# A change to a kernel

A Trainium2 kernel in raw Bass. Each change is traced through the code before it is run; then its result is given, and at the end why.

## The inputs

From the reference program:

~~~python
D_MODEL = 1024
BATCH = 1
SEQ = 512
DEPTH = 1
D_MIX = D_MODEL
HEAD_DIM = 64
ATTN_WIDTH = D_MIX // 2
CONV_WIDTH = D_MIX - ATTN_WIDTH
N_HEADS = ATTN_WIDTH // HEAD_DIM
N_KV_HEADS = 2
GQA_GROUP = N_HEADS // N_KV_HEADS
KV_WIDTH = N_KV_HEADS * HEAD_DIM
N_CONV_GROUPS = CONV_WIDTH // HEAD_DIM
WINDOW = 128
CONV_K = 3
IN_WIDTH = ATTN_WIDTH + 2 * KV_WIDTH + 3 * CONV_WIDTH
N_KEYS = 128
N_EXPERTS = N_KEYS * N_KEYS
PEER_HEADS = 8
PEER_TOPK = 16
D_KEY = 256
D_HALF = D_KEY // 2
PEER_CHUNK = 128
EPS = 1e-6
NEG = -1e30
GRID_W = 64
F32 = jnp.float32
HY_WIDTH = D_MODEL // 4
NA_HEAD_DIM = 64
NA_WIDTH = D_MODEL // 2
NA_HEADS = NA_WIDTH // NA_HEAD_DIM
POOL_WIDTH = D_MODEL // 4
POOL_WINDOWS = (2, 4, 8, 16)
POOL_GROUPS = len(POOL_WINDOWS)
POOL_GROUP_DIM = POOL_WIDTH // POOL_GROUPS
IN_WIDTH_2 = 3 * HY_WIDTH + 3 * NA_WIDTH + POOL_WIDTH
SHORT_CONV = 3
FILTER_EMB = 33
FILTER_BANDS = (FILTER_EMB - 1) // 2
FILTER_HIDDEN = 64
DECAY_FAST = 0.3
DECAY_SLOW = 1.5
def setup_inputs(seed=0):
    out = dict(first_inputs(seed))
    for name, value in second_inputs(seed + 1).items():
        if name != "x":
            out[name + "_2"] = value
    return out
def setup_inputs(seed=0):
    import zlib
    import numpy as np
    out = dict(_drawn_inputs(seed))
    spreads = {}
    factors = {'attn_sinks': 64.0,
     'attn_out_g': 3.065,
     'conv_out_g': 3.553,
     'norm2_g': 2.739,
     'norm1_g_2': 2.71,
     'hy_short_b_2': 2.717,
     'hy_f_b1_2': 3.338,
     'hy_f_b2_2': 3.04,
     'hy_f_freq_2': 5.482,
     'na_rpb_2': 7.916,
     'mix_norm_g_2': 3.263,
     'norm2_g_2': 4.824,
     'final_g_2': 8.749}
    for name, (base, spread) in spreads.items():
        noise = np.random.default_rng([zlib.crc32(name.encode()), seed]).standard_normal(out[name].shape)
        drawn = base * np.exp(spread * noise) if base else spread * noise
        out[name] = __import__('jax').numpy.asarray(drawn.astype(out[name].dtype))
    for name, factor in factors.items():
        out[name] = (out[name] * factor).astype(out[name].dtype)
    return out
~~~

## The kernel

This version passes the check below. Parts that the changes do not touch are left out, as marked.

~~~python
from contextlib import ExitStack
import concourse.bass as bass
import numpy as np
from concourse import mybir
F32 = mybir.dt.float32
U32 = mybir.dt.uint32
F32R = mybir.dt.float32r
ALU = mybir.AluOpType
ACT = mybir.ActivationFunctionType
AX = mybir.AxisListType
P = 128
T = 512
NT = T // P
D = 1024
KD = D // P
DH = 64
NH = 8
BANK = 512
# ... lines 19 to 32 left out
NPAIR = NE // 2
class Steps:
    def __init__(self, eng, sem, base=0):
        self.eng, self.sem, self.base, self.n = eng, sem, base, 0
# ... lines 37 to 46 left out
        for sem in self.sems:
            self.nc.gpsimd.sem_clear(sem)
            self.nc.release_semaphore(sem)
    def sb(self, name, shape, dt=F32):
        return self.enter_context(self.nc.sbuf_tensor(f"{self.name}_{name}", shape, dt))
    def ps(self, name, shape, dt=F32):
        return self.enter_context(self.nc.psum_tensor(f"{self.name}_{name}", shape, dt))
    def sem(self, name):
        self.sems.append(self.nc.alloc_semaphore(f"{self.name}_{name}"))
        return self.sems[-1]
# ... lines 57 to 60 left out
def rows(vector_dram, n):
    return vector_dram.partition_broadcast(n)
def weight_tiles(w_dram):
    return w_dram.rearrange("(k p) n -> p k n", p=P)
def norm_phase(nc, name, ident, x, g_dram, width=D, groups=1, scale=None, shift=None,
# ... lines 66 to 68 left out
    with Scope(nc, name) as s:
# ... lines 70 to 79 left out
        g_loaded, squared, sq_summed, mean_ready, root_ready = (s.sem(n) for n in (
# ... lines 81 to 89 left out
        with nc.Block() as block:
            @block.sync
            def _(sp):
                sp.dma_start(g_rows[:], rows(g_dram, P)).then_inc(g_loaded, 16)
                if out_dram is not None:
                    for t in range(NT):
                        sp.wait_ge(h_ready, t + 1)
                        sp.dma_start(out_dram[t * P:(t + 1) * P, :], h[:, t, :]).then_inc(stored, 16)
                    sp.wait_ge(stored, 16 * NT)
            @block.scalar
            def _(act):
                for t in range(NT):
                    if t >= 2:
                        act.wait_ge(squared if groups == 1 else sq_summed, t - 1)
                    nc.scalar.activation(square[:, t % 2, :], x[:, t, :], ACT.Square,
                                         accum_out=mean[:, t:t + 1] if groups == 1 else None).then_inc(squared, 1)
                act.wait_ge(mean_ready, 1)
                nc.scalar.activation(root[:], mean[:], ACT.Sqrt).then_inc(root_ready, 1)
                if to_t is not None:
                    for b in range(NT * n_banks):
                        act.wait_ge(turn_done, b + 1)
                        split_hi(nc.scalar, part_of(b, 0), turned[:, b, 0:per_bank, :]).then_inc(hi_ready, 1)
            @block.vector
            def _(dve):
                step = Steps(dve, dve_step)
                g = g_rows
                if scale is not None:
                    dve.wait_ge(g_loaded, 16)
# ... lines 118 to 134 left out
                dve.wait_ge(g_loaded, 16)
# ... lines 136 to 158 left out
            def _(pe):
                if to_t is None:
                    return
                for b in range(NT * n_banks):
                    t, half = b // n_banks, b % n_banks
                    pe.wait_ge(h_ready, t + 1)
                    for j in range(per_bank):
                        c = half * per_bank + j
                        last = nc.tensor.transpose(turned[:, b, j, :], h_of(t)[:, c * P:(c + 1) * P], ident[:])
                    last.then_inc(turn_done, 1)
# ... lines 169 to 189 left out
            def _(sp):
                for p, (n, h) in enumerate(pieces):
                    if p >= RAW:
                        sp.wait_ge(lo_ready, p - RAW + 1)
                    for to, src in chunks[n][0](raw[:, p % RAW], slice(h * TILES, (h + 1) * TILES)):
                        sp.dma_start(to, src).then_inc(loaded[p % RAW], 16)
                    if p == 0:
                        for to, src in extra_loads:
                            sp.dma_start(to, src).then_inc(extra, 16)
            @block.tensor
            def _(pe):
                for p, (n, h) in enumerate(pieces):
                    pe.wait_ge(lo_ready, p + 1)
                    if h == 0 and n >= 2:
                        for sem, on_act in ((dve_taken, False), (act_taken, True)):
                            if taken_by[on_act][n - 2]:
                                pe.wait_ge(sem, taken_by[on_act][n - 2])
                    w = split[:, p % SPLIT]
                    for o, (m, cols, operands, _, _) in enumerate(chunks[n][1]):
                        for k in range(TILES):
                            for i, (w_part, part) in enumerate(((0, 0), (0, 1), (1, 0))):
                                a, b = operands(w[:, w_part, k], part, h * TILES + k)
                                last = nc.tensor.matmul(
                                    banks[0:m, 4 * (n % 2) + o, 0:cols], a, b,
                                    start=(h == 0 and k == 0 and i == 0),
                                    stop=(h == PARTS - 1 and k == TILES - 1 and i == 2))
                    last.then_inc(piece_done, 1)
# ... lines 217 to 230 left out
            def _(act):
                def split_piece(p):
                    act.wait_ge(loaded[p % RAW], need[p])
                    if p >= SPLIT:
                        act.wait_ge(piece_done, p - SPLIT + 1)
                    cols = chunks[pieces[p][0]][2]
                    split_hi(nc.scalar, split[:, p % SPLIT, 0, :, cols], raw[:, p % RAW, :, cols]).then_inc(hi_ready, 1)
                run(act, nc.scalar, True, act_taken, Steps(act, act_step), split_piece)
            @block.vector
            def _(dve):
                def split_piece(p):
                    dve.wait_ge(hi_ready, p + 1)
                    cols = chunks[pieces[p][0]][2]
                    split_lo(nc.vector, split[:, p % SPLIT, 1, :, cols], raw[:, p % RAW, :, cols],
                             split[:, p % SPLIT, 0, :, cols]).then_inc(lo_ready, 1)
                run(dve, nc.vector, False, dve_taken, Steps(dve, dve_step), split_piece)
# ... lines 247 to 273 left out
            def _(act):
                for j, job in enumerate(jobs):
                    for m, (tile, _, _) in enumerate(job):
                        nc.scalar.activation(square[:, j, m, :], tile, ACT.Square).then_inc(squared, 1)
                for j in range(n):
                    act.wait_ge(mean_ready, j + 1)
                    nc.scalar.activation(root[:, j, :], mean[:, j, :], ACT.Sqrt).then_inc(root_ready, 1)
                for m, (_, _, _, c) in enumerate(flat):
                    act.wait_ge(normed_ready, m + 1)
                    split_hi(nc.scalar, to_t[:, 0, c, :], normed[:, m, :]).then_inc(hi_ready, 1)
            @block.tensor
            def _(pe):
                done = 0
                for j, job in enumerate(jobs):
                    for m in range(len(job)):
                        done += 1
                        pe.wait_ge(squared, done)
                        last = nc.tensor.matmul(sum_ps[:, j, :], ones_of, square[:, j, m, :],
                                                start=(m == 0), stop=(m == len(job) - 1))
                    last.then_inc(summed, 1)
            @block.vector
            def _(dve):
                step = Steps(dve, dve_step)
                for j in range(n):
                    dve.wait_ge(summed, j + 1)
                    nc.vector.tensor_scalar(mean[:, j, :], sum_ps[:, j, :], 1.0 / width, EPS, ALU.mult,
                                            ALU.add).then_inc(mean_ready, 1)
                for j in range(n):
                    dve.wait_ge(root_ready, j + 1)
                    step(nc.vector.reciprocal(rstd[:, j, :], root[:, j, :]))
                    for m, (of, tile, gain, c) in enumerate(flat):
                        if of == j:
                            nc.vector.scalar_tensor_tensor(
                                out=normed[:, m, :], in0=tile, scalar=gain, in1=rstd[:, j, :],
                                op0=ALU.mult, op1=ALU.mult).then_inc(normed_ready, 1)
                for m, (_, _, _, c) in enumerate(flat):
                    dve.wait_ge(hi_ready, m + 1)
                    split_lo(nc.vector, to_t[:, 1, c, :], normed[:, m, :], to_t[:, 0, c, :])
def first_projection(nc, A, h_t, feat, values, raw):
# ... lines 313 to 316 left out
    with Scope(nc, "in1b") as s:
        bias = s.sb("bias", [P, 18])
# ... lines 319 to 350 left out
            def _(dve):
                nc.vector.tensor_tensor(values[:], values[:],
                                        v_bias[:].unsqueeze(1).to_broadcast([P, NT, P]), ALU.add)
def out_projection(nc, name, w_dram, mix_t, x, bias_dram=None, gate=None):
    w = weight_tiles(w_dram)
    with Scope(nc, name + "b") as s:
        b_rows = s.sb("b_rows", [P, D])
# ... lines 358 to 386 left out
            def _(sp):
                for half in range(2):
                    sp.dma_start(keys_t[:, half::2, :], A[f"keys_t{half + 1}"]).then_inc(loaded, 16)
            @block.tensor
            def _(pe):
                pe.wait_ge(loaded, 32)
                for g in range(4 * NT):
                    t, b = g // 4, g % 4
                    if g >= 8:
                        pe.wait_ge(dve_copied if g % 2 else act_copied, (g - 8) // 2 + 1)
                    for j in range(4):
                        last = nc.tensor.matmul(score_ps[:, g % 8, j, :], query_t[:, 4 * b + j, t * P:(t + 1) * P],
                                                keys_t[:, 4 * b + j, :], start=True, stop=True)
                    last.then_inc(scored, 1)
# ... lines 401 to 405 left out
            def _(act):
                copies(act, nc.scalar.copy, 0, act_copied)
            @block.vector
            def _(dve):
                copies(dve, nc.vector.tensor_copy, 1, dve_copied)
# ... lines 411 to 413 left out
        self.nc, self.A, self.h_t, self.dots_dram = nc, A, h_t, dots_dram
# ... lines 415 to 482 left out
            def _(sp):
                for turn in range(2, n_turns):
                    sp.wait_ge(coef_ready, 2 * (turn - 1))
                    values.load_dots(sp, turn, dots_dram)
                    if turn % 2 == 0:
                        values.load_weights(sp, turn // 2, weight_dram)
                    sp.wait_ge(v_lo, turn - 1)
                    values.load_rows(sp, turn)
            @block.scalar
            def _(act):
                def split(turn, b, i):
                    act.wait_ge(v_loaded[b], i * 16 + 16)
                    act.wait_ge(summed, turn + 1)
                    split_hi(nc.scalar, v[:, b, 0], v_raw[:, b]).then_inc(v_hi, 1)
                    act.wait_ge(coef_ready, turn * 2 + 2)
                    split_hi(nc.scalar, coef_split[:, b, 0], coef[:, b]).then_inc(coef_hi, 1)
                turns(act, split)
            @block.gpsimd
            def _(pool):
                for c in range(P):
                    sparse.gather(pool, c)
# ... lines 504 to 571 left out
HY, NA, PW = 256, 512, 256
# ... lines 573 to 599 left out
        self.A = A
# ... lines 601 to 618 left out
def moe_phase(nc, A, ident, x, h_row, h_dram, rows_stored, logit_t, rstd, pieces, out):
    KF = FF // P
    UNITS = pieces.UNITS
    with Scope(nc, "moe") as s:
# ... lines 623 to 641 left out
        gate = s.sb("gate", [P, NPAIR])
# ... lines 643 to 673 left out
        with nc.Block() as block:
            @block.sync
            def _(sp):
                for n in range(pieces.EARLY, pieces.ring):
                    pieces.load(sp, n)
                sp.dma_start(iota[:], rows(A["iota512"], P)).then_inc(iota_loaded, 16)
                sp.dma_start(g_rows[:], rows(A["final_g_2"], P)).then_inc(g_loaded, 16)
                for n in range(pieces.ring, 2 * UNITS * NPAIR):
                    sp.wait_ge(used, (n - pieces.ring) // 2 + 1)
                    pieces.load(sp, n)
                for t in range(NT):
                    sp.wait_ge(row_ready, t + 1)
                    sp.dma_start(out[t * P:(t + 1) * P, :], x[:, t, :]).then_inc(stored, 16)
                sp.wait_ge(stored, 16 * NT)
            @block.gpsimd
            def _(pool):
                pool.wait_ge(rows_stored, 16 * NT)
                pool.wait_ge(token_ready, 1)
                for i in range(NPAIR):
                    if i >= 2:
                        pool.wait_ge(xs_turned, 2 * (i - 1))
                    nc.gpsimd.indirect_dma_start(
                        out=xs(i), out_offset=None, in_=h_dram,
                        in_offset=bass.IndirectOffsetOnAxis(ap=token_u[:, i:i + 1], axis=0)).then_inc(gathered[i], 16)
# ... lines 698 to 838 left out
            def _(dve):
                step = Steps(dve, dve_step)
                def choose():
# ... lines 842 to 864 left out
                    nc.vector.tensor_copy(gate[:], list_ps[:, NPAIR:2 * NPAIR]).then_inc(gate_ready, 1)
# ... lines 866 to 899 left out
                dve.wait_ge(g_loaded, 16)
# ... lines 901 to 910 left out
        self.eng, self.sem, self.n = eng, sem, 0
# ... lines 912 to 922 left out
        self.rows = s.sb(f"{name}_rows", [P, self.NR, D])
# ... lines 924 to 933 left out
def peer_first_phase(nc, A, ident, dots, shared, score, choice, h_row, expert, slot_coef, weight_dram, gathered, values):
# ... lines 935 to 942 left out
    with Scope(nc, "peer") as s:
# ... lines 944 to 970 left out
        (iota_loaded, order, shift_ready, exp_ready, expert_ready, choice_ready, turned, choice_turned, hot1_ready,
         hot2_ready, gated, product_done, staged, h_ready, slot_gelu_ready) = (s.sem(x) for x in (
# ... lines 973 to 982 left out
        with nc.Block() as block:
            @block.sync
            def _(sp):
                sp.dma_start(iota[:], rows(A["iota"], P)).then_inc(iota_loaded, 16)
# ... lines 987 to 1016 left out
            def _(pool):
                dots.credits(pool, "gpsimd")
                with pool.Fori(0, LOOPS) as i:
                    for j in range(LOOP):
                        dots.split_pool(pool, i * LOOP + j, i, j)
                for r in range(LOOPS * LOOP - FIRST, LEFT):
                    dots.split_pool(pool, FIRST + r, (FIRST + r) // LOOP, (FIRST + r) % LOOP)
                    if r == -1:
                        pool.wait_ge(expert_ready, 1)
                        for c in range(sparse.NR):
                            sparse.gather(pool, c)
                    for c in slots_of(r):
                        if c >= sparse.NR:
                            sparse.gather(pool, c)
            @block.tensor
            def _(pe):
# ... lines 1033 to 1036 left out
                for r in range(LOOPS * LOOP - FIRST, LEFT):
# ... lines 1038 to 1045 left out
                    if n is not None:
                        pe.wait_ge(hot2_ready, n + 1)
                        pe.wait_ge(gated, n + 1)
# ... lines 1049 to 1055 left out
            def _(act):
# ... lines 1057 to 1064 left out
                def gate_set(n):
# ... lines 1066 to 1069 left out
                    last.then_inc(gated, 1)
# ... lines 1071 to 1178 left out
class Attention:
    OUT = 2
    def __init__(self, nc, s, ident, units, q_of, k_of, v_of, bias_of, o_of, keys_max, sinks=None, minus_sinks=None,
                 bias_wait=None):
        self.nc, self.ident, self.units, self.n = nc, ident, units, len(units)
# ... lines 1184 to 1201 left out
    def pe_step(self, pe, i):
# ... lines 1203 to 1218 left out
        if i >= 3:
# ... lines 1220 to 1223 left out
            values = self.v_of(*self.units[j])
# ... lines 1225 to 1228 left out
    def act_step(self, act, i):
# ... lines 1230 to 1237 left out
        if i < self.n:
# ... lines 1239 to 1242 left out
            nc.scalar.activation(self.expd[:, i % 3, 0:kw], self.biased[:, i % 3, 0:kw], ACT.Exp, scale=-1.0,
                                 bias=self.minus_top[:, i:i + 1],
                                 accum_out=self.total[:, i:i + 1]).then_inc(self.exp_ready, 1)
            if self.sinks is not None:
                nc.scalar.activation(self.sink_exp[:, i:i + 1], self.sinks(*self.units[i]), ACT.Exp,
                                     bias=self.minus_top[:, i:i + 1]).then_inc(self.sink_ready, 1)
# ... lines 1249 to 1274 left out
def opening_phase(nc, A, ident, x, ada, to_t, ones, loads, ada_dram, spec_dram):
# ... lines 1276 to 1278 left out
    with Scope(nc, "open") as s:
# ... lines 1280 to 1322 left out
        with nc.Block() as block:
            @block.sync
            def _(sp):
# ... lines 1326 to 1338 left out
                sp.dma_start(b_row[0:P:32, :], A["b_ada"][0:4 * BANK].rearrange("(j n) -> j n", j=4)).then_inc(b_loaded, 16)
                sp.dma_start(x[:], A["x"][0].rearrange("(t p) d -> p t d", p=P)).then_inc(x_loaded, 16)
                sp.dma_start(decay[:], A["decay"].rearrange("(t p) c -> p t c", p=P)).then_inc(decay_loaded, 16)
                sp.dma_start(g_rows[:], rows(A["norm1_g"], P)).then_inc(g_loaded, 16)
# ... lines 1343 to 1390 left out
            def _(act):
# ... lines 1392 to 1398 left out
                act.dma_start(ada_dram[0], row[0:P:32, :]).then_inc(row_stored, 16)
# ... lines 1400 to 1402 left out
                act.dma_start(ada[:, 0:2, :].rearrange("p i d -> p (i d)"),
                              rows(ada_dram[0].rearrange("j n -> (j n)"), P)).then_inc(ada_loaded, 16)
# ... lines 1405 to 1419 left out
            def _(dve):
# ... lines 1421 to 1436 left out
                dve.wait_ge(b_loaded, 16)
# ... lines 1438 to 1449 left out
                nc.vector.tensor_scalar(mean[:], mean[:], 1.0 / D, EPS, ALU.mult, ALU.add).then_inc(mean_ready, 1)
                dve.wait_ge(ada_loaded, 16)
                dve.wait_ge(g_loaded, 16)
                step(nc.vector.scalar_tensor_tensor(out=gain[:], in0=ada[:, 1, :], scalar=1.0, in1=g_rows[:],
# ... lines 1454 to 1460 left out
                for t in range(NT):
                    step(nc.vector.scalar_tensor_tensor(out=h[:, t, :], in0=x[:, t, :], scalar=rstd[:, t:t + 1],
                                                        in1=gain[:], op0=ALU.mult, op1=ALU.mult))
                    nc.vector.tensor_tensor(h[:, t, :], h[:, t, :], ada[:, 0, :], ALU.add).then_inc(h_ready, 1)
# ... lines 1465 to 1471 stand in the diff
    with Scope(nc, "att1") as s:
        mask = s.sb("mask", [P, 2 * P])
# ... lines 1474 to 1477 left out
        att = Attention(
            nc, s, ident, [(n, h) for n in range(NT) for h in range(NH)],
            q_of=lambda n, h: feat[part(h), h // 2, n * P:(n + 1) * P],
            k_of=lambda n, h: feat[part(h), 4 + h // 4, max(n - 1, 0) * P:(n + 1) * P],
            v_of=lambda n, h: [values[:, c, 64 * (h // 4):64 * (h // 4) + 64] for c in range(max(n - 1, 0), n + 1)],
            bias_of=lambda n, h: mask[:, P:2 * P] if n == 0 else mask[:],
            o_of=lambda n, h: attn[:, n, DH * h:DH * h + DH], keys_max=2 * P,
            sinks=lambda n, h: sinks[:, h:h + 1], minus_sinks=lambda n, h: minus_sinks[:, h:h + 1])
# ... lines 1486 to 1492 stand in the diff
        slots = w_raw[:].rearrange("p (a b) n -> p a (b n)", a=SLOTS)
        conv_y = s.sb("conv_y", [P, 4, T])
# ... lines 1495 to 1498 left out
        b_rows = s.sb("b_rows", [P, 2, BANK])
# ... lines 1500 to 1503 left out
        loaded = [s.sem(f"loaded{i}") for i in range(SLOTS)]
        (mask_loaded, taps_loaded, c_loaded, b_zeroed, b_loaded, minus_ready, silu_ready, wide_ready, used, row_ready,
# ... lines 1506 to 1511 stand in the diff
             "conv_hi", "tile_squared", "tile_summed", "tile_mean", "tile_root", "tile_inv", "tile_normed", "tile_hi"))
        def pieces_of(i):
# ... lines 1514 to 1516 left out
        def part_t(hl, t):
            return mix_t[:, hl, 0:4, t * P:(t + 1) * P]
        with nc.Block() as block:
            @block.sync
            def _(sp):
                sp.dma_start(mask[:], A["window_mask"]).then_inc(mask_loaded, 16)
                sp.dma_start(sinks[:], rows(A["attn_sinks"], P)).then_inc(mask_loaded, 16)
# ... lines 1524 to 1526 left out
                for r in range(2):
                    sp.dma_start(b_rows[0:P:32, r, :],
                                 A["b_ada"][4 * BANK * (r + 1):4 * BANK * (r + 2)].rearrange("(j n) -> j n", j=4)
                                 ).then_inc(b_loaded, 16)
                def spread(r):
                    sp.wait_ge(row_ready, r + 1)
                    sp.dma_start(ada_dram[r + 1], row[0:P:32, r, :]).then_inc(row_stored, 16)
                    sp.wait_ge(row_stored, 16 * (r + 1))
                    for i, to in enumerate((ada[:, 2, :], ada[:, 3, :]) if r == 0 else (ada[:, 4, :], gate2[:])):
                        sp.dma_start(to, rows(ada_dram[r + 1, 2 * i:2 * i + 2].rearrange("j n -> (j n)"), P)
                                     ).then_inc(ada_loaded, 16)
                for p in range(PIECES):
                    if p >= SLOTS:
                        sp.wait_ge(used, p - SLOTS + 1)
                    r, k = p // KD, p % KD
                    sp.dma_start(slots[:, p % SLOTS], w[:, k, 4 * BANK * (r + 1):4 * BANK * (r + 2)]
# ... lines 1543 to 1548 stand in the diff
                    sp.dma_start(w_raw[:, 2 * j:2 * j + 2], weight_tiles(A["w_out"])[:, 2 * j:2 * j + 2, :]).then_inc(w_loaded, 16)
                spread(1)
                sp.wait_ge(ada_loaded, 64)
                sp.wait_ge(w_loaded, 16 * (2 + SLOTS))
            @block.gpsimd
            def _(pool):
                step = Steps(pool, pool_step)
                step(nc.gpsimd.memset(z[:, :, 0:2], 0.0))
                step(nc.gpsimd.tensor_tensor(z[:, :, 2:T + 2], feat[:, 10:14, :], feat[:, 14:18, :], ALU.mult))
                pool.wait_ge(taps_loaded, 16)
                for j in range(3):
                    step(nc.gpsimd.tensor_tensor(conv_y[:] if j == 0 else term[:], z[:, :, j:j + T],
                                                 taps[:, :, j:j + 1].to_broadcast([P, 4, T]), ALU.mult))
                    if j > 0:
                        step(nc.gpsimd.tensor_tensor(conv_y[:], conv_y[:], term[:], ALU.add))
                nc.gpsimd.tensor_tensor(conv_y[:], conv_y[:], feat[:, 6:10, :], ALU.mult).then_inc(conv_done, 1)
                pool.wait_ge(conv_done, 1)
                for c in range(4):
                    pool.wait_ge(conv_inv, c + 1)
                    nc.gpsimd.tensor_tensor(conv_y[:, c, :], conv_y[:, c, :], conv_rstd[:, c, :],
                                            ALU.mult).then_inc(conv_normed, 1)
                    if c >= 1:
                        pool.wait_ge(conv_hi, c)
# ... lines 1572 to 1577 stand in the diff
                    att.pe_step(pe, i)
                    for p in pieces_of(i):
                        if p == 0:
# ... lines 1581 to 1588 left out
                    if i in CONV_STEPS:
# ... lines 1590 to 1594 left out
                        nc.tensor.matmul(side_ps, halves[:], conv_square[:, c % 2, :], start=True,
                                         stop=True).then_inc(side_done, 1)
                    if i in TURN_STEPS:
# ... lines 1598 to 1600 left out
                        for j in range(4):
                            last = nc.tensor.transpose(side_turned[:, j, :], attn[:, t, j * P:(j + 1) * P], ident[:])
                        last.then_inc(side_done, 1)
            @block.scalar
            def _(act):
# ... lines 1606 to 1610 left out
                for i in range(att.steps):
                    att.act_step(act, i)
                    if i in (12, 20, 28):
# ... lines 1614 to 1617 left out
                        nc.scalar.activation(head_square[:], attn[:, t, :], ACT.Square).then_inc(tile_squared, 1)
                    if i + 1 in CONV_STEPS:
                        c = CONV_STEPS.index(i + 1)
                        act.wait_ge(conv_done, 1)
                        if c >= 2:
                            act.wait_ge(side_done, c - 1)
                        nc.scalar.activation(conv_square[:, c % 2, :], conv_y[:, c, :], ACT.Square).then_inc(conv_squared, 1)
                    if i == ROOTS:
# ... lines 1626 to 1628 left out
                        nc.scalar.activation(conv_rstd[:], conv_rstd[:], ACT.Sqrt).then_inc(conv_root, 1)
                    if ROOTS + 2 <= i < ROOTS + 6:
                        c = i - ROOTS - 2
                        act.wait_ge(conv_normed, c + 1)
                        split_hi(nc.scalar, mix_t[:, 0, 4 + c, :], conv_y[:, c, :]).then_inc(conv_hi, 1)
# ... lines 1634 to 1641 left out
            def _(dve):
                nc.vector.memset(b_rows[:], 0.0).then_inc(b_zeroed, 1)
# ... lines 1644 to 1646 left out
                for i in range(att.steps):
                    att.dve_step(dve, i)
                    for r in range(2):
                        if i == 1 + max(j for j in range(att.steps) if KD * (r + 1) - 1 in pieces_of(j)):
                            dve.wait_ge(used, KD * (r + 1))
                            dve.wait_ge(b_loaded, 32)
                            dve.wait_ge(b_zeroed, 1)
                            nc.vector.tensor_tensor(row[:, r, :], ada_ps[:, r, :], b_rows[:, r, :], ALU.add).then_inc(row_ready, 1)
# ... lines 1655 to 1667 left out
                    if ROOTS + 1 <= i < ROOTS + 5:
                        c = i - ROOTS - 1
                        dve.wait_ge(conv_root, 1)
                        nc.vector.reciprocal(conv_rstd[:, c, :], conv_rstd[:, c, :]).then_inc(conv_inv, 1)
                    if i in (23, 25, 33):
# ... lines 1673 to 1676 left out
                        scale_heads(nc.vector, attn[:, t, :], head_rstd[:, heads(t)]).then_inc(tile_normed, 1)
# ... lines 1678 to 1691 left out
def second_mixer(nc, A, ident, h_t, qk, values, attn, hy_y, pool_y, spec_dram):
# ... lines 1693 to 1702 left out
    with Scope(nc, "mix2") as s:
# ... lines 1704 to 1708 left out
        att = Attention(
# ... lines 1710 to 1714 left out
            o_of=lambda t, h: attn[:, t, DH * h:DH * h + DH], keys_max=T, bias_wait=table_wait)
        raw = s.sb("raw", [P, 3 * KD * P])
        split = s.sb("split", [P, 2, 2, KD, P], F32R)
        feat = s.sb("feat", [P, 2, T])
# ... lines 1719 to 1755 left out
        with nc.Block() as block:
            @block.sync
            def _(sp):
# ... lines 1759 to 1770 left out
                for g, half in enumerate(group_rows):
                    sp.dma_start(inv[half, g // 2, :], rows(A["pool_inv"][g], 64)).then_inc(pool_loaded, 16)
# ... lines 1773 to 1952 left out
def logits_phase(nc, A, ident, x, h_row, h_dram, rows_stored, logit_t, rstd, pieces):
    COPIES = P // NE
    with Scope(nc, "ro") as s:
        acts = s.sb("acts", [P, 2, KD, T], F32R)
# ... lines 1957 to 1959 left out
        gain_col = s.sb("gain_col", [P, KD])
# ... lines 1961 to 1973 left out
        with nc.Block() as block:
            @block.sync
            def _(sp):
                sp.dma_start(w[:], weight_tiles(A["w_router_2"][0])).then_inc(w_loaded, 16)
                sp.dma_start(gain_col[:], A["router_gain_col"]).then_inc(w_loaded, 16)
                sp.dma_start(g_rows[:], rows(A["norm2_g_2"][0], P)).then_inc(g_loaded, 16)
                for n in range(pieces.EARLY):
                    pieces.load(sp, n)
                for t in range(NT):
                    sp.wait_ge(row_ready, t + 1)
                    sp.dma_start(h_dram[t * P:(t + 1) * P, :], h_row[:, t, :]).then_inc(rows_stored, 16)
            @block.tensor
            def _(pe):
                for b in range(2 * NT):
                    for j in range(4):
                        c = 4 * (b % 2) + j
                        last = nc.tensor.transpose(bank(b)[:, j, :], x[:, b // 2, c * P:(c + 1) * P], ident[:])
                    last.then_inc(turned, 1)
                pe.wait_ge(w_lo, 1)
                pe.wait_ge(lo_ready, 2 * NT)
                for k in range(KD):
                    for i, (h_part, w_part) in enumerate(((0, 0), (0, 1), (1, 0))):
                        last = nc.tensor.matmul(banks[:, 0, :], w_split[:, w_part, k, :], acts[:, h_part, k, :],
                                                start=(k == 0 and i == 0), stop=(k == KD - 1 and i == 2))
                last.then_inc(logits_done, 1)
            @block.scalar
            def _(act):
                for b in range(2 * NT):
                    act.wait_ge(turned, b + 1)
                    split_hi(nc.scalar, part_of(b, 0), bank(b)).then_inc(hi_ready, 1)
                    if b == 4:
                        act.wait_ge(w_scaled, 1)
                        split_hi(nc.scalar, w_split[:, 0].rearrange("p k (r e) -> p k r e", r=COPIES),
                                 w_gain[:].unsqueeze(2).to_broadcast([P, KD, COPIES, NE])).then_inc(w_hi, 1)
# ... lines 2008 to 2017 left out
            def _(dve):
                step = Steps(dve, dve_step)
                for b in range(2 * NT):
                    if b == 2:
                        dve.wait_ge(w_loaded, 32)
                        nc.vector.tensor_tensor(w_gain[:], w[:], gain_col[:].unsqueeze(2).to_broadcast([P, KD, NE]),
# ... lines 2024 to 2026 left out
                    if b == 5:
                        dve.wait_ge(w_hi, 1)
                        split_lo(nc.vector, w_split[:, 1].rearrange("p k (r e) -> p k r e", r=COPIES),
                                 w_gain[:].unsqueeze(2).to_broadcast([P, KD, COPIES, NE]),
                                 w_split[:, 0].rearrange("p k (r e) -> p k r e", r=COPIES)).then_inc(w_lo, 1)
                dve.wait_ge(squared, NT)
                nc.vector.tensor_scalar(mean[:], mean[:], 1.0 / D, EPS, ALU.mult, ALU.add).then_inc(mean_ready, 1)
                dve.wait_ge(root_ready, 1)
                step(nc.vector.reciprocal(rstd[:], root[:]))
                dve.wait_ge(g_loaded, 16)
# ... lines 2037 to 2039 left out
class ValueRows:
    def __init__(self, nc, s, A, shared):
        self.A = A
# ... lines 2043 to 2047 left out
        self.raw = room(4 * D).rearrange("p (b a d) -> p b a d", b=2, a=2)
# ... lines 2049 to 2066 left out
    return eng.tensor_tensor(heads_, heads_, factors.unsqueeze(2).to_broadcast([P, NH, DH]), ALU.mult)
def first_out_phase(nc, A, ident, x, attn, mix_t, w_raw, gain_col, gate, scale, shift, h_row):
    LAST = NT - 1
# ... lines 2070 to 2076 stand in the diff
        part = s.sb("part", [P, 2, HALF])
        head_mean = s.sb("head_mean", [P, NH])
        head_root = s.sb("head_root", [P, NH])
        head_rstd = s.sb("head_rstd", [P, NH])
        half_sum = s.sb("half_sum", [P, 2, NT])
        mean = s.sb("mean", [P, NT])
        root = s.sb("root", [P, NT])
        rstd = s.sb("rstd", [P, NT])
# ... lines 2085 to 2093 stand in the diff
             "done", "scaled", "x_ready", "gain_ready", "squared", "mean_ready", "root_ready", "inv_ready", "row_scaled",
             "h_ready", "turned", "hi_ready", "lo_ready", "mean_step"))
        def cols(half):
            return slice(half * HALF, (half + 1) * HALF)
        def h_of(t):
            return h_row[:] if t == 0 else h[:, t % 2, :]
        def part_t(hl, t, half):
            return mix_t[:, hl, 4 * half:4 * half + 4, t * P:(t + 1) * P]
# ... lines 2102 to 2116 stand in the diff
                    g = 2 * t + half
                    if g >= 4:
                        pe.wait_ge(scaled, g - 3)
                    if t == LAST:
                        pe.wait_ge(last_lo, 1)
                    for k in range(KD):
                        if t == 0:
                            pe.wait_ge(w_lo, KD * half + k + 1)
                        for i, (m_part, w_part) in enumerate(((0, 0), (0, 1), (1, 0))):
                            last = nc.tensor.matmul(out_ps[:, g % 4, :], mix_t[:, m_part, k, t * P:(t + 1) * P],
# ... lines 2127 to 2129 left out
                def turn(t):
                    for half in range(2):
# ... lines 2132 to 2134 left out
                        for j in range(4):
                            c = 4 * half + j
                            last = nc.tensor.transpose(turn_ps[:, half, j, :], h_of(t)[:, c * P:(c + 1) * P], ident[:])
# ... lines 2138 to 2140 left out
                for j in range(4):
                    last = nc.tensor.transpose(last_ps[:, j, :], attn[:, LAST, j * P:(j + 1) * P], ident[:])
# ... lines 2143 to 2150 left out
            def _(act):
                def weights(k, half):
                    nc.scalar.activation(w[:, 0, k, cols(half)], w_raw[:, k, cols(half)], ACT.Copy,
                                         scale=gain_col[:, k:k + 1]).then_inc(w_hi, 1)
# ... lines 2155 to 2166 left out
                nc.scalar.activation(part[:, 0, :], attn[:, LAST, :], ACT.Square).then_inc(last_squared, 1)
                weights(0, 0)
                weights(1, 0)
                act.wait_ge(last_mean, 1)
                nc.scalar.activation(head_root[:], head_mean[:], ACT.Sqrt).then_inc(last_root, 1)
# ... lines 2172 to 2184 left out
            def _(dve):
                step = Steps(dve, mean_step)
                def weights(k, half):
                    n = KD * half + k
                    dve.wait_ge(w_hi, n + 1)
                    nc.vector.scalar_tensor_tensor(out=w[:, 1, k, cols(half)], in0=w_raw[:, k, cols(half)],
                                                   scalar=gain_col[:, k:k + 1], in1=w[:, 0, k, cols(half)].bitcast(F32),
                                                   op0=ALU.mult, op1=ALU.subtract).then_inc(w_lo, 1)
                def add(t, half):
                    g = 2 * t + half
                    dve.wait_ge(done, g + 1)
                    if g == 0:
                        dve.wait_ge(last_summed, 1)
                    if g >= 2:
                        dve.wait_ge(x_ready, g - 1)
# ... lines 2200 to 2206 stand in the diff
                    dve.wait_ge(squared, 2 * t + 2)
                    step(nc.vector.tensor_tensor(mean[:, t:t + 1], half_sum[:, 0, t:t + 1], half_sum[:, 1, t:t + 1], ALU.add))
                    nc.vector.tensor_scalar(mean[:, t:t + 1], mean[:, t:t + 1], 1.0 / D, EPS, ALU.mult,
# ... lines 2210 to 2227 left out
                dve.wait_ge(last_squared, 1)
                nc.vector.tensor_reduce(head_mean[:], part[:, 0, :].rearrange("p (g w) -> p g w", g=NH), AX.X,
                                        ALU.add).then_inc(last_summed, 1)
                dve.wait_ge(last_summed, 1)
                nc.vector.tensor_scalar(head_mean[:], head_mean[:], 1.0 / DH, EPS, ALU.mult, ALU.add).then_inc(last_mean, 1)
                weights(0, 0)
                weights(1, 0)
                dve.wait_ge(last_root, 1)
                nc.vector.reciprocal(head_rstd[:], head_root[:]).then_inc(last_inv, 1)
                dve.wait_ge(last_inv, 1)
                scale_heads(nc.vector, attn[:, LAST, :], head_rstd[:]).then_inc(last_normed, 1)
# ... lines 2239 to 2245 left out
                dve.wait_ge(g_loaded, 16)
# ... lines 2247 to 2257 left out
def program(nc, A, out, taps=None):
# ... lines 2259 to 2265 left out
                    def _(sp):
                        sp.dma_start(taps[name], buf[:].bitcast(F32)).then_inc(done, 16)
                        sp.wait_ge(done, 16)
    h_dram = nc.dram_tensor("h_rows", (T, D), F32, kind="Internal").ap()
    ada_dram = nc.dram_tensor("ada_rows", (3, 4, BANK), F32, kind="Internal").ap()
# ... lines 2271 to 2273 left out
    with Scope(nc, "all") as g:
        x = g.sb("x", [P, NT, D])
        ident = g.sb("ident", [P, P])
        halves = g.sb("halves", [P, P])
        ones = g.sb("ones", [P, P])
        u_gathered, v_gathered = ([g.sem(f"{n}_gathered{i}") for i in range(SparseTokens.NR)] for n in "uv")
        with Scope(nc, "one") as b1:
            gate2 = b1.sb("gate2", [P, D])
            h_row = b1.sb("h_row", [P, D])
            expert = b1.sb("expert", [P, P], U32)
            slot_coef = b1.sb("slot_coef", [P, P])
            acts = b1.sb("acts", [P, 2, KD, T], F32R)
            with Scope(nc, "adas") as b0:
                ada = b0.sb("ada", [P, 5, D])
                shift1, scale1, gate1, shift2, scale2 = (ada[:, i, :] for i in range(5))
                opening_phase(nc, A, ident, x, ada, acts, ones, ((ident[:], A["ident"]), (halves[:], A["halves"])),
                              ada_dram, spec_dram)
                tap("h_t", acts)
                w_raw = b0.sb("w_raw", [P, KD, D])
                attn = b0.sb("attn", [P, NT, NH * DH])
                gain_col = b0.sb("gain_col", [P, KD])
                with Scope(nc, "mixin") as mi:
# ... lines 2296 to 2302 stand in the diff
                choice = p.sb("choice", [P, 3, NT, P])
                shared = p.sb("shared", [P, 2 * NT * NC * NKEY])
                score = shared[:, 0:NT * NC * NKEY].rearrange("p (t c n) -> p t c n", t=NT, c=NC)
                query_t = shared[:, NT * NC * NKEY:].rearrange("p (c t) -> p c t", c=NC)
                values = ValueRows(nc, p, A, shared)
                query_projection(nc, A, acts, query_t)
                peer_score_phase(nc, A, query_t, score)
                with Scope(nc, "dots") as d:
                    dots = ExpertDots(nc, d, A, acts, h_row, dots_dram)
                    peer_first_phase(nc, A, ident, dots, shared, score, choice, h_row, expert, slot_coef, weight_dram, u_gathered, values)
                    tap("choice", choice)
                peer_value_phase(nc, A, dots_dram, weight_dram, x, gate2[:], expert, slot_coef, v_gathered, values)
            norm_phase(nc, "nf", ident, x, A["final_g"], keep=x)
            tap("x2", x)
        with Scope(nc, "two") as b2:
            acts = b2.sb("acts", [P, 2, KD, T], F32R)
            norm_phase(nc, "n3", ident, x, A["norm1_g_2"][0], to_t=acts)
            gain = b2.sb("gain", [P, KD])
            load_columns(nc, "mg", gain, A["mix_norm_g_col"])
            attn = b2.sb("attn", [P, NT, NA])
            with Scope(nc, "hy") as hy:
                hy_y = hy.sb("hy_y", [P, 2, T])
                pool_y = hy.sb("pool_y", [P, 2, T])
                with Scope(nc, "qkv") as m:
                    qk = m.sb("qk", [P, 8, T])
                    values = m.sb("values", [P, NT, NA])
                    second_projection(nc, A, acts, qk, values)
                    second_mixer(nc, A, ident, acts, qk, values, attn, hy_y, pool_y, spec_dram)
                tap("pool_y", pool_y)
                tap("hy_y", hy_y)
                tap("attn2", attn)
                column_norm_phase(nc, "hn", [
                    [(y[:, i, :], gain[:, c + i:c + i + 1], c + i) for i in range(2)]
                    for y, c in ((hy_y, 0), (pool_y, 6))], ones[:], HY, acts)
            norm_phase(nc, "an2", ident, attn, A["mix_norm_g_2"][0, HY:HY + NA], width=NA, to_t=acts, t_chunk0=2)
            tap("mix_t2", acts)
            out_projection(nc, "out2", A["w_out_2"][0], acts, x)
        tap("x3", x)
        h_rows = g.sb("h_rows", [P, NT, D])
# ... lines 2342 to 2344 left out
        logits_phase(nc, A, ident, x, h_rows, h_dram, rows_stored, logit_t, rstd, pieces)
        moe_phase(nc, A, ident, x, h_rows, h_dram, rows_stored, logit_t, rstd, pieces, out[0])
# ... lines 2347 to 2351 left out
            def _(sp):
                sp.dma_start(dst[:], columns_dram).then_inc(loaded, 16)
                sp.wait_ge(loaded, 16)
def shape_tables():
    f = np.float32
    c = {}
    c["ident"] = np.eye(P, dtype=f)
# ... lines 2359 to 2426 left out
~~~

## The check

Each version is built for the chip and then run in the instruction-level simulator with its race detector on. The run must end, and the outputs must be finite and agree with the reference within bounds. A version can fail by a data race, a semaphore race, a deadlock, NaN or inf, wrong values, a read of memory that it has not written, or a refusal by the build. The simulator fills memory that was never written with NaN and refuses most reads of bytes that still belong to an earlier tile.

## Change 1, to the kernel above

~~~diff
--- before.py
+++ after.py
@@ -1465,7 +1465,7 @@
                     if t >= 1:
                         rest(t - 1)
                 rest(NT - 1)
-def first_mixer(nc, A, ident, halves, feat, values, attn, ada, gate2, ada_dram, w_raw, mix_t, gain_col):
+def first_mixer(nc, A, ident, halves, x, feat, values, attn, ada, gate2, ada_dram, w_raw, mix_t, gain_col):
     PIECES, SLOTS = 2 * KD, 4
     CONV_STEPS, ROOTS, TURN_STEPS = (16, 17, 18, 19), 22, (24, 26, 34)
     w = weight_tiles(A["w_ada"])
@@ -1486,7 +1486,7 @@
         z = s.sb("z", [P, 4, T + 2])
         taps = s.sb("taps", [P, 4, 3])
         term = s.sb("term", [P, 4, T])
-        conv_square, conv_rstd = z[:, 0:2, 0:T], term
+        conv_square, conv_rstd, bias = z[:, 0:2, 0:T], term, z[:, 2:4, 0:T]
         c_col = s.sb("c_col", [P, KD])
         silu_col = s.sb("silu_col", [P, KD])
         silu_wide = s.sb("silu_wide", [P, KD, 32])
@@ -1506,6 +1506,7 @@
          row_stored, ada_loaded, pool_step) = (s.sem(n) for n in (
              "mask_loaded", "taps_loaded", "c_loaded", "b_zeroed", "b_loaded", "minus_ready", "silu_ready", "wide_ready",
              "used", "row_ready", "row_stored", "ada_loaded", "pool_step"))
+        bias_loaded, bias_scaled = s.sem("bias_loaded"), s.sem("bias_scaled")
         (w_loaded, conv_done, conv_squared, side_done, side_taken, conv_root, conv_inv, conv_normed, conv_hi, tile_squared,
          tile_summed, tile_mean, tile_root, tile_inv, tile_normed, tile_hi) = (s.sem(n) for n in (
              "w_loaded", "conv_done", "conv_squared", "side_done", "side_taken", "conv_root", "conv_inv", "conv_normed",
@@ -1543,6 +1544,8 @@
                                  ).then_inc(loaded[p % SLOTS], 16)
                 sp.dma_start(gain_col[:, 0:4], A["attn_out_g_col"]).then_inc(w_loaded, 16)
                 sp.dma_start(gain_col[:, 4:8], A["conv_out_g_col"]).then_inc(w_loaded, 16)
+                sp.wait_ge(conv_done, 1)
+                sp.dma_start(bias, rows(A["b_out"].rearrange("(a n) -> a n", a=2), P)).then_inc(bias_loaded, 16)
                 spread(0)
                 for j in range(SLOTS):
                     sp.wait_ge(used, PIECES - SLOTS + 1 + j)
@@ -1572,6 +1575,14 @@
                         split_lo(nc.gpsimd, mix_t[:, 1, 4 + c - 1, :], conv_y[:, c - 1, :], mix_t[:, 0, 4 + c - 1, :])
                 pool.wait_ge(conv_hi, 4)
                 split_lo(nc.gpsimd, mix_t[:, 1, 7, :], conv_y[:, 3, :], mix_t[:, 0, 7, :])
+                pool.wait_ge(bias_loaded, 16)
+                pool.wait_ge(ada_loaded, 32)
+                nc.gpsimd.tensor_tensor(bias, bias, ada[:, 2, :].rearrange("p (a n) -> p a n", a=2),
+                                        ALU.mult).then_inc(bias_scaled, 1)
+                pool.wait_ge(bias_scaled, 1)
+                for t in range(NT):
+                    part_x = x[:, t, :].rearrange("p (a n) -> p a n", a=2)
+                    nc.gpsimd.tensor_tensor(part_x, part_x, bias, ALU.add)
             @block.tensor
             def _(pe):
                 for i in range(att.steps):
@@ -2070,7 +2081,6 @@
     HALF = D // 2
     with Scope(nc, "out1") as s:
         w = s.sb("w", [P, 2, KD, D], F32R)
-        b_rows = s.sb("b_rows", [P, D])
         g_rows = s.sb("g_rows", [P, D])
         square = s.sb("square", [P, HALF])
         h = s.sb("h", [P, 2, D])
@@ -2085,9 +2095,9 @@
         out_ps = s.ps("out_ps", [P, 4, BANK])
         last_ps = s.ps("last_ps", [P, 4, P])
         turn_ps = s.ps("turn_ps", [P, 2, 4, P])
-        (b_loaded, g_loaded, gated, b_added, w_hi, w_lo, last_squared, last_summed, last_mean, last_root, last_inv,
+        (g_loaded, w_hi, w_lo, last_squared, last_summed, last_mean, last_root, last_inv,
          last_normed, last_turned, last_hi, last_lo) = (s.sem(n) for n in (
-             "b_loaded", "g_loaded", "gated", "b_added", "w_hi", "w_lo", "last_squared", "last_summed", "last_mean",
+             "g_loaded", "w_hi", "w_lo", "last_squared", "last_summed", "last_mean",
              "last_root", "last_inv", "last_normed", "last_turned", "last_hi", "last_lo"))
         (done, scaled, x_ready, gain_ready, squared, mean_ready, root_ready, inv_ready, row_scaled, h_ready, turned, hi_ready,
          lo_ready, mean_step) = (s.sem(n) for n in (
@@ -2102,15 +2112,7 @@
         with nc.Block() as block:
             @block.sync
             def _(sp):
-                sp.dma_start(b_rows[:], rows(A["b_out"], P)).then_inc(b_loaded, 16)
                 sp.dma_start(g_rows[:], rows(A["norm2_g"], P)).then_inc(g_loaded, 16)
-            @block.gpsimd
-            def _(pool):
-                pool.wait_ge(b_loaded, 16)
-                nc.gpsimd.tensor_tensor(b_rows[:], b_rows[:], gate, ALU.mult).then_inc(gated, 1)
-                pool.wait_ge(gated, 1)
-                for t in range(NT):
-                    nc.gpsimd.tensor_tensor(x[:, t, :], x[:, t, :], b_rows[:], ALU.add).then_inc(b_added, 1)
             @block.tensor
             def _(pe):
                 def product(t, half):
@@ -2200,7 +2202,6 @@
                     nc.vector.tensor_tensor(part[:, half, :], out_ps[:, g % 4, :], gate[:, cols(half)],
                                             ALU.mult).then_inc(scaled, 1)
                     dve.wait_ge(scaled, g + 1)
-                    dve.wait_ge(b_added, t + 1)
                     nc.vector.tensor_tensor(x[:, t, cols(half)], part[:, half, :], x[:, t, cols(half)],
                                             ALU.add).then_inc(x_ready, 1)
                 def norm(t):
@@ -2296,7 +2297,7 @@
                     feat = mi.sb("feat", [P, 18, T])
                     values = mi.sb("values", [P, NT, P])
                     first_projection(nc, A, acts, feat, values, w_raw)
-                    first_mixer(nc, A, ident, halves, feat, values, attn, ada, gate2, ada_dram, w_raw, acts, gain_col)
+                    first_mixer(nc, A, ident, halves, x, feat, values, attn, ada, gate2, ada_dram, w_raw, acts, gain_col)
                 first_out_phase(nc, A, ident, x, attn, acts, w_raw, gain_col, gate1, scale2, shift2, h_row)
                 tap("x1", x)
             with Scope(nc, "pe") as p:
~~~

### Trace

**Step 1, the hunks in order.**
- The `first_mixer` signature gains `x`.
- `bias` becomes an alias of `z[:, 2:4, 0:T]`, where `z` is [128, 4, 514]; `conv_square` stays at `z[:, 0:2, 0:T]`.
- Semaphores `bias_loaded` and `bias_scaled` are allocated.
- SP waits `conv_done >= 1`, then loads `b_out` into `bias`, before `spread(0)`.
- Pool, after its last `split_lo`, waits `bias_loaded` 16 and `ada_loaded` 32. It multiplies `bias` by `ada[:, 2, :]`, then adds `bias` to the four tiles of `x`.
- `first_out_phase` loses `b_rows`, the semaphores `b_loaded`, `gated` and `b_added`, the SP load, the whole Pool block and the DVE wait on `b_added`.
- The call passes `x`.

**Step 2, shapes and placement of `bias`.** `z[:, 2:4, 0:T]` is [128, 2, 512]. Its rows start at elements 1028 and 1542 and end at 2054, inside the 2056 of a partition. `conv_square` ends at element 514 + 512 = 1026, so the two aliases share no byte. The source `b_out`, 1024 elements, becomes [2, 512] and is broadcast to 128 partitions. The earlier callers give `partition_broadcast` one-dimensional views and its body is not printed; nothing shown makes a two-dimensional view illegal. Both sides have 128·2·512 elements, and the partition is dim 0 of the SBUF side.

**Step 3, are old readers of `z` finished when the DMA writes?** Pool reads `z[:, :, j:j+T]` for j = 0, 1, 2 inside `step(...)`, and then issues the product with `feat[:, 6:10, :]`, which raises `conv_done`. The body of `Steps` is left out, but its constructor holds an engine, a semaphore and a count, and the chain `conv_y`, `term`, `conv_y` already depends on each result. SP passes `conv_done >= 1` only after the last product. Later uses of `z` are the ACT squares and the PE read of `conv_square`, rows 0 and 1 only. The load is ordered after the old contents' use.

**Step 4, can SP's new wait block the cycle?** Pool needs `taps_loaded` 16 to reach `conv_done`. That load must sit in SP's unprinted lines 1524 to 1526, or on another queue, before the pieces. All 16 pieces and both `gain_col` loads are issued ahead of the new wait. Nothing printed on Pool before `conv_done` waits for `spread(0)` or `used`. Pool's tail needs `ada_loaded`, which SP's spreads supply; those need `row_ready` from DVE and `used`, not Pool's tail. No cycle appears.

**Step 5, what does `ada_loaded >= 32` mean?** The increments come from `spread`:
`for i, to in enumerate((ada[:, 2, :], ada[:, 3, :]) if r == 0 else (ada[:, 4, :], gate2[:]))`, each with `.then_inc(ada_loaded, 16)`.
- r = 0, i = 0: A0 writes `ada[:, 2, :]`, +16.
- r = 0, i = 1: A1 writes `ada[:, 3, :]`, +16.
- r = 1, i = 0: B0 writes `ada[:, 4, :]`, +16.
- r = 1, i = 1: B1 writes `gate2`, +16.

The total is 64. Before the change the printed wait on this semaphore was SP's `sp.wait_ge(ada_loaded, 64)`, which only the full set can meet. The new Pool wait stops half-way.

**Step 6, is B0 held until A0 and A1 have landed?** After `spread(0)` SP runs j = 0..3: it waits `used` 13, 14, 15, 16 and issues a `w_out` load each time on `w_loaded`. `spread(1)` then waits `row_ready` 2, stores `row[.., 1, :]`, waits `row_stored` 32 and issues B0 and B1. None of these waits names `ada_loaded`. `row_ready` 2 comes from DVE after `used` 16, `b_loaded` 32 and `b_zeroed` 1, and none of those follows from A0 landing. `row_stored` 32 covers the two stores to `ada_dram`, not the loads from it.

So A0, A1, B0 and B1 may all be in flight together. Counts A1 = 16 and B0 = 16 meet Pool's 32 while A0 is missing. Partial engine increments mix too: 8 + 8 from A0 and A1, plus 16 from B0, also give 32.

**Step 7, could queue order rescue it?** All four are issued from SP. The DMA page of the Trainium skill says completion is not FIFO per issuing engine. It also warns that two in-flight DMAs on one semaphore can pass an intermediate threshold before the earlier one has landed. The issue order A0, A1, B0, B1 therefore orders neither their increments nor their writes.

**Step 8, does Pool or another engine close the gap?** Pool's preceding wait `bias_loaded >= 16` covers the bias load, issued before A0. Its `conv_hi` 4 and `conv_inv` waits hang on the convolution norm. Neither implies A0, and neither makes B0 wait for Pool: SP has no wait on `bias_scaled`. The increments of B0 and B1 are unordered with Pool's wait at 32. That is a wait which different increments can meet.

**Step 9, the remaining Pool work.** The product reads `bias` and `ada[:, 2, :]` viewed as [128, 2, 512], all SBUF fp32 and legal on GpSimd. `bias_scaled` 1 is waited before the adds. The four adds touch disjoint tiles of `x`, and no printed line of `first_mixer`'s other queues touches `x`. Names match: the first argument after `halves` is `x` in both definition and call.

**Step 10, the removed waits.** `b_added >= t + 1` guarded `x[:, t]` in the out phase. The adds now sit in an earlier Block and Scope, so the order rests on the end of that block, as it does for Pool's `mix_t` writes. `gate` is `ada[:, 2, :]`, covered by SP's wait for 64. `b_rows` and the three semaphores have no remaining printed use. Algebraically `x + gate·b_out` is the same sum, added earlier.

**Step 11, weighing.** Space shrinks in `out1` and does not grow in `att1`. Deadlock, aliasing and shapes close. The open fault is `pool.wait_ge(ada_loaded, 32)` against four unordered DMA increments totalling 64. In an ordinary run A0 and A1 probably land long before B0, so values would likely be right. An order-based detector should still object to the later increments of the same semaphore. The unordered read of `ada[:, 2, :]` is a consequence of it. The forecast is a semaphore race on `ada_loaded`.

Verdict before the run: it fails with a semaphore race (chance of passing: 14 in 100).

### Result

The version failed with a semaphore race.

~~~text
SemaphoreRace: Pool (I-1313) waits for semaphore $183 att1_ada_loaded >= 32, which can be met by SP (I-1259) (incremented it to 16), SP (I-1260) (incremented it to 32) and also by SP (I-1272) (incremented it to 48), SP (I-1273) (incremented it to 64): on hardware the wait may pass after either.
~~~

## Trying a fix

Steps 5 and 6 found this fault. The message's `ada_loaded >= 32` is Pool's new wait (I-1313); SP's I-1259 and I-1260 are A0 and A1, and I-1272 and I-1273 are B0 and B1. A repair must order the second pair after the first, which one SP wait before `spread(1)` does.

~~~diff
--- before.py
+++ after.py
@@ -1551,4 +1551,5 @@
                     sp.wait_ge(used, PIECES - SLOTS + 1 + j)
                     sp.dma_start(w_raw[:, 2 * j:2 * j + 2], weight_tiles(A["w_out"])[:, 2 * j:2 * j + 2, :]).then_inc(w_loaded, 16)
+                sp.wait_ge(ada_loaded, 32)
                 spread(1)
                 sp.wait_ge(ada_loaded, 64)
~~~

SP issues B0 and B1 only after both earlier loads have given their full 32, so their increments follow the ones that Pool counts. The new wait needs only loads that SP itself issued in `spread(0)`, so it adds no cycle, and it takes no memory. The remaining risk is a fault that the first one hid, in the aliased `bias` or in the moved adds to `x`; the printed order supports both. Chance of passing: 90 in 100.

The patched version passed the check.

The pass confirms that holding `spread(1)` behind `sp.wait_ge(ada_loaded, 32)` removes the race; the patched version was not run on a chip. It cures the fault and keeps the whole change, but gives up any overlap of the second pair's loads with the first's. "A repair must order the second pair after the first" is too strong: a semaphore of its own for the first pair would also do.

## Why change 1 failed

The Trainium skill's DMA page gives the rule: completion is not FIFO per issuing engine, and DMAs in flight on one semaphore can fill each other's count. Before the change, the printed wait, `sp.wait_ge(ada_loaded, 64)`, needed the full set. On a chip, Pool could by the same rule read `ada[:, 2, :]` before it lands; no chip run shows it.

The trace in hindsight. The forecast was right. Steps 5, 7 and 8 decided it, with the finding of step 6 that no wait holds B0 and B1 behind A0 and A1. The two mixes of step 6, 16 + 16 and 8 + 8 + 16, both sum to 32, but they are badly chosen for the chip. By the same DMA page a load of 128 partitions runs on all 16 engines, and an engine's increment lands only after that engine's earlier writes, so a full 16 from B0 would mean that A0 had landed. Unequal progress of the engines is what leaves A0 missing: all four increments from eight engines and none from the other eight also give 32. The `z` offsets 1026, 1028 and 2054 hold. Step 3 rested on the unprinted body of `Steps`, step 4 on the unprinted issue of the `taps` load, and step 2 on the unprinted `partition_broadcast`. The pass of the patched version, which keeps all three, settles these doubts for the simulator only, as it does the moved additions to `x` in step 10.

To carry over. When a change adds a wait below the total of a semaphore that several DMAs raise, check that the later DMAs are issued only after the earlier ones are known to have landed; otherwise add that order, wait for the total, or give the awaited group its own semaphore.
